# A change to a kernel

A Trainium2 kernel in raw Bass. Each change is traced through the code before it is run; then its result is given, and at the end why.

## The inputs

From the reference program:

~~~python
D_MODEL = 1024
BATCH = 1
SEQ = 256
DEPTH = 2
DEC_BATCH = 1
DEC_SEQ = 256
PAST_LEN = 128
GRID_W = 64
Q_BLOCK = 128
HEAD_DIM = 64
EPS = 1e-6
A_HEADS = 8
A_KV_HEADS = 2
A_GROUP = A_HEADS // A_KV_HEADS
A_WIDTH = A_HEADS * HEAD_DIM
A_KV_WIDTH = A_KV_HEADS * HEAD_DIM
ROT_FREQS = HEAD_DIM // 4
ROPE_THETA = 10000.0
B_HEADS = 4
B_V_DIM = 2 * HEAD_DIM
B_QK_WIDTH = B_HEADS * 2 * HEAD_DIM
B_WIDTH = B_HEADS * B_V_DIM
N_BRANCHES = 2
IN_COLS = A_WIDTH + 2 * A_KV_WIDTH + 2 * B_QK_WIDTH + B_WIDTH + N_BRANCHES * D_MODEL
REL_BUCKETS = 32
REL_MAX_DIST = 128
N_EXPERTS = 16
N_GROUPS = 4
EXPERTS_PER_GROUP = N_EXPERTS // N_GROUPS
TOP_K = 2
D_FF_EXPERT = 512
kernel_name = 'hybrid_gqa_diffattn_grouped_moe_encoder'
_drawn_inputs = setup_inputs
def setup_inputs(seed: int = 0) -> dict:
    key = jax.random.key(seed)
    ks = jax.random.split(key, 32)
    f32 = jnp.float32
    def nrm(k, shape, scale):
        return jax.random.normal(k, shape, f32) * scale
    return {
        'x_prompt': nrm(ks[0], (BATCH, SEQ, D_MODEL), 1.0),
        'x_sample': nrm(ks[1], (DEC_BATCH, DEC_SEQ, D_MODEL), 1.0),
        'c_prompt': nrm(ks[2], (BATCH, D_MODEL), 1.0),
        'c_sample': nrm(ks[3], (DEC_BATCH, D_MODEL), 1.0),
        'w_ada': nrm(ks[4], (DEPTH, D_MODEL, 6 * D_MODEL), 0.5 * D_MODEL ** -0.5),
        'b_ada': nrm(ks[5], (DEPTH, 6 * D_MODEL), 0.02),
        'norm_attn': 1.0 + nrm(ks[6], (DEPTH, D_MODEL), 0.02),
        'norm_ffn': 1.0 + nrm(ks[7], (DEPTH, D_MODEL), 0.02),
        'w_in': nrm(ks[8], (DEPTH, D_MODEL, IN_COLS), D_MODEL ** -0.5),
        'q_norm_a': 1.0 + nrm(ks[9], (DEPTH, HEAD_DIM), 0.02),
        'k_norm_a': 1.0 + nrm(ks[10], (DEPTH, HEAD_DIM), 0.02),
        'lambda_q1': nrm(ks[11], (DEPTH, HEAD_DIM), 0.1),
        'lambda_k1': nrm(ks[12], (DEPTH, HEAD_DIM), 0.1),
        'lambda_q2': nrm(ks[13], (DEPTH, HEAD_DIM), 0.1),
        'lambda_k2': nrm(ks[14], (DEPTH, HEAD_DIM), 0.1),
        'subln_b': 1.0 + nrm(ks[15], (DEPTH, B_V_DIM), 0.02),
        'rel_bias': nrm(ks[16], (REL_BUCKETS, B_HEADS), 0.5),
        'w_branch_a': nrm(ks[17], (DEPTH, A_WIDTH, D_MODEL), A_WIDTH ** -0.5),
        'w_branch_b': nrm(ks[18], (DEPTH, B_WIDTH, D_MODEL), B_WIDTH ** -0.5),
        'w_out': nrm(ks[19], (DEPTH, D_MODEL, D_MODEL), D_MODEL ** -0.5),
        'w_router': nrm(ks[20], (D_MODEL, N_EXPERTS), D_MODEL ** -0.5),
        'router_bias': nrm(ks[21], (N_EXPERTS,), 0.01),
        'w_gate': nrm(ks[22], (DEPTH, N_EXPERTS, D_MODEL, D_FF_EXPERT), D_MODEL ** -0.5),
        'w_up': nrm(ks[23], (DEPTH, N_EXPERTS, D_MODEL, D_FF_EXPERT), D_MODEL ** -0.5),
        'w_down': nrm(ks[24], (DEPTH, N_EXPERTS, D_FF_EXPERT, D_MODEL), D_FF_EXPERT ** -0.5),
        'final_norm': 1.0 + nrm(ks[25], (D_MODEL,), 0.02),
    }
def setup_inputs(seed=0):
    import zlib
    import numpy as np
    out = dict(_drawn_inputs(seed))
    spreads = {}
    factors = {'norm_attn': 3.598,
     'q_norm_a': 8.0,
     'k_norm_a': 5.418,
     'lambda_q1': 3.363,
     'lambda_k1': 3.605,
     'lambda_q2': 3.302,
     'lambda_k2': 3.561,
     'subln_b': 3.761,
     'final_norm': 2.797}
    for name, (base, spread) in spreads.items():
        noise = np.random.default_rng([zlib.crc32(name.encode()), seed]).standard_normal(out[name].shape)
        drawn = base * np.exp(spread * noise) if base else spread * noise
        out[name] = __import__('jax').numpy.asarray(drawn.astype(out[name].dtype))
    for name, factor in factors.items():
        out[name] = (out[name] * factor).astype(out[name].dtype)
    return out
~~~

## The kernel

This version passes the check below. Parts that the changes do not touch are left out, as marked.

~~~python
import math
from contextlib import ExitStack
import numpy as np
import concourse.bass as bass
from concourse import mybir
F32 = mybir.dt.float32
F32R = mybir.dt.float32r
I32 = mybir.dt.int32
ALU = mybir.AluOpType
ACT = mybir.ActivationFunctionType
AX = mybir.AxisListType.X
P = 128
D = 1024
KC = D // P
SEQ = 256
GROUPS = 2
TOK = SEQ * GROUPS
TT = TOK // P
DEPTH = 2
HD = 64
# ... lines 21 to 26 left out
NE = 16
# ... lines 28 to 34 left out
MAX_TILES = 2 * TOK // P + NE
TILE_ROWS = MAX_TILES * P
BUCKETS = 32
BIG = 1e30
CONST_COLS = {}
_at = 0
for _name, _n in (("ident", P), ("ones", P), ("bd64", P), ("rot", P), ("tri", P), ("cos", SEQ), ("sin", SEQ),
                  ("lower", EPG * EPG), ("tile_no", MAX_TILES), ("tile_at", MAX_TILES + 1), ("place", P),
                  ("expert_at", NE), ("later_at", NE), ("first_of", MAX_TILES),
                  ("tok_no", 2 * TOK // P), ("by_expert", NE), ("bucket", 512)):
    CONST_COLS[_name] = (_at, _n)
    _at += _n
CONST_W = _at
KEPT_W = CONST_COLS["bucket"][0]
RING = 6
ADA = MC * P // 512
# ... lines 51 to 63 left out
PARTS_BEFORE = 16
# ... lines 65 to 90 left out
def constants():
# ... lines 92 to 109 left out
    axis = np.where((i % HD) // 32 == 0, 0, 1)
# ... lines 111 to 118 left out
    bucket = np.where(rel > 0, 16, 0) + np.where(n < 8, n, np.minimum(large, 15))
# ... lines 120 to 134 left out
PERIODS = len(PAIRS)
# ... lines 136 to 263 left out
def build_trunk(nc, t_in, y_prompt, y_sample):
    layer_uses_of = [psum_uses(layer_uses(layer)) for layer in range(DEPTH)]
    layer_count = layer_uses_of[DEPTH - 1][1]
# ... lines 267 to 269 left out
    with ctx:
        def sb(name, shape, dt=F32):
            return ctx.enter_context(nc.sbuf_tensor(name, shape, dt))
        def sem(name):
# ... lines 274 to 279 stand in the diff
            hT = under.enter_context(nc.sbuf_tensor("hT", [P, KC, TOK], F32))
        w_lo = [sb(f"w_lo{s}", [P, 4096], F32R) for s in range(4)]
        w_hi = sb("w_hi", [P, W_BUFS, KC, P], F32R)
        x_hi = sb("x_hi", [P, KC, TOK], F32R)
        x_lo = sb("x_lo", [P, KC, TOK], F32R)
        xT = sb("xT", [P, KC, TOK])
        bias = sb("bias", [P, B_HEADS, 2, SEQ])
        rel_rows = bias[:, :, :, :].rearrange("p h t s -> p h (t s)")
        const = sb("const", [P, KEPT_W])
        with ExitStack() as under:
            zone = under.enter_context(nc.sbuf_tensor("zone", [P, 13 * 1024], F32))
# ... lines 291 to 293 left out
        def part(at, n):
            return z[:, at:at + n]
# ... lines 296 to 311 left out
        o_hi = {"ga": [part_r(11264 + 512 * c, TOK) for c in range(4)],
                "gb": [part_r((8192, 8704, 10240, 10752)[c], TOK) for c in range(4)]}
        o_lo = {"ga": [part_r(512 * c, TOK) for c in range(4)], "gb": [part_r(2048 + 512 * c, TOK) for c in range(4)]}
# ... lines 315 to 317 left out
        xg_lo = part_r(8192, 2048).rearrange("p (b c n) -> p b c n", b=2, c=KC)
        y_row = part(10240, 2048).rearrange("p (b d) -> p b d", b=2)
        aT_hi = part_r(12288, 512).rearrange("p (f n) -> p f n", f=FC)
# ... lines 321 to 326 stand in the diff
        relb = part(9216, 4)
        relb_wide = part(9220, 512).rearrange("p (h q) -> p h q", h=B_HEADS)
        bucket = part(9732, 512)
        x_square = part(12288, 1024)
        x_diag = part(11264, TOK).rearrange("p (t n) -> p t n", t=TT)
        x_rms = part(11776, 2 * TT).rearrange("p (i t) -> p i t", i=2)
        gate_rows = ring[1][:, 0:GROUPS * D].rearrange("p (g d) -> p g d", g=GROUPS)
        norm_row = ring[1][:, GROUPS * D:(GROUPS + 1) * D]
        gate_diag = ring[2][:, 0:GROUPS * D].rearrange("p (g c n) -> p g c n", g=GROUPS, c=KC)
        x_squares = ring[2][:, GROUPS * D:(GROUPS + 1) * D]
        with ExitStack() as under:
            tmp = under.enter_context(nc.sbuf_tensor("tmp", [P, 2, TOK], F32))
        br_hi = sb("br_hi", [P, 2, 4, P], F32R)
        root = sb("root", [P, 2, TOK])
        squares = root[:, :, SEQ:TOK]
        silu = tmp
        act_rows = root[:, 0, :]
        rstd = sb("rstd", [P, TOK])
# ... lines 345 to 362 left out
        ob_rms = sb("ob_rms", [P, 2, 2 * PERIODS])
# ... lines 364 to 368 left out
        logits = part(12288, TOK)
        tok_root2 = part(12800, TT)
        tok_rstd2 = part(12808, TT)
        spread_diag = part(8192, TOK).rearrange("p (t n) -> p t n", t=TT)
        beats = part(11392, 512).rearrange("p (i q a b) -> p i q a b", i=2, a=EPG, b=EPG)
        picked = part(11904, (TT + 1) * NE)
        rank = part(11984, (TT + 1) * NE)
# ... lines 376 to 381 stand in the diff
        reached = part(9216, 200).rearrange("p (m i) -> p m i", m=2 * TT)
        in_tile = part(9416, 192).rearrange("p (m i) -> p m i", m=2 * TT)
        at_place = part(4096, 1024).rearrange("p (m r) -> p m r", m=2 * TT)
        row_f = part(9608, 3 * MAX_TILES).rearrange("p (w i) -> p w i", w=3)
        row_i = sb("row_i", [P, 2, MAX_TILES], I32)
        row_now = sb("row_now", [P, 2, 2], I32)
        four = sb("four", [P, 4, TT])
        ends = sb("ends", [P, 2, 8 + NE])
        by_tile = zone[0:1, 10976:10976 + MAX_TILES * NE].rearrange("p (i e) -> p i e", i=MAX_TILES)
        plan_f = sb("plan_f", [1, 4 + MAX_TILES])
        plan_i = sb("plan_i", [1, 4 + MAX_TILES], I32)
# ... lines 393 to 398 left out
        def K(name, rows=P):
            at, n = CONST_COLS[name]
            return const[0:rows, at:at + n]
        names = ["mod_ready", "ada_rows", "x_hi_ready", "x_lo_ready", "w_hi_ready", "w_lo_ready",
                 "vaT_ready", "sq_ready", "sumsq_ready", "xn_ready", "h_ready_a", "h_ready_v", "qkb_ready",
                 "v_ready", "rope_in", "rope_done",                  "oa_ready", "ob_root", "got_weighed", "mix_ready", "ob_ready", "gate_ready", "m_ready", "br_hi_ready", "br_lo_ready",
# ... lines 405 to 409 left out
        S = {n: sem(n) for n in names}
# ... lines 411 to 415 left out
        w_landed = [[sem(f"w_landed{par}{k}") for k in range(3)] for par in range(2)]
        xg_landed = [sem(f"xg_landed{par}") for par in range(2)]
# ... lines 418 to 423 stand in the diff
        sp_passed = sem("sp_passed")
        passed = sem("passed")
# ... lines 426 to 430 left out
        part_used = sem("part_used")
# ... lines 432 to 436 left out
        y_ready = sem("y_ready")
        y_sent = [sem(f"y_sent{par}") for par in range(2)]
        y_stored = [sem(f"y_stored{par}") for par in range(2)]
# ... lines 440 to 443 left out
        in_rel = sem("in_rel")
# ... lines 445 to 470 left out
            def step(self, ins):
                ins.then_inc(self.handle, 1)
                self.n += 1
            def last(self):
                self.eng.wait_ge(self.handle, self.n)
# ... lines 476 to 483 left out
        def pairs_of(eng):
            eng.wait_ge(S["plan_ready"], 1)
            before = eng.value_load(plan_i[0:1, 0:1], min_val=0, max_val=(DEPTH - 1) * MAX_TILES // 2)
            rest = eng.value_load(plan_i[0:1, 2:3], min_val=NE // 2 - 1, max_val=MAX_TILES // 2 - 1)
# ... lines 488 to 499 left out
        def wait_h(eng, c):
            if c in SHIFT_ACT:
                eng.wait_ge(S["h_ready_a"], KC - len(SCALE_DVE) + SHIFT_ACT.index(c) + 1)
            else:
                eng.wait_ge(S["h_ready_v"], [k for k in range(KC) if k not in SHIFT_ACT].index(c) + 1)
        @block.sync
        def _(sp):
            def load(layer, b):
                dst = ring[SLOT[b]][:, :]
                if b.startswith("ada"):
                    src = t_in["w_ada"][layer:layer + 1, :, int(b[3:]) * 512:(int(b[3:]) + 1) * 512]\
                        .rearrange("o (p k) n -> p (o k) n", k=KC)
                    dst = dst.rearrange("p (k n) -> p k n", k=KC)
                elif b in W_IN:
                    at, n = W_IN[b]
                    src = t_in["w_in"][layer:layer + 1, :, at:at + n].rearrange("o (k p) n -> p (o k) n", p=P)
                    dst = dst[:, 0:KC * n].rearrange("p (k n) -> p k n", k=KC)
                elif b == "bra":
                    src = t_in["w_branch_a"][layer:layer + 1, :, :].rearrange("o (k p) n -> p (o k) n", p=P)
                    dst = dst.rearrange("p (k n) -> p k n", k=A_GROUP)
                elif b == "brb":
                    src = t_in["w_branch_b"][layer:layer + 1, :, :].rearrange("o (k p) n -> p (o k) n", p=P)
                    dst = dst.rearrange("p (k n) -> p k n", k=B_HEADS)
                else:
                    half = int(b[2:])
                    src = t_in["w_out"][layer:layer + 1, :, half * 512:(half + 1) * 512]\
# ... lines 526 to 534 stand in the diff
                                 y_dram.rearrange("(j t p) d -> p j t d", j=2, p=P)[:, :, t, :])\
                      .then_inc(got_rows[t], 16)
            for t in range(TT):
                x_in = t_in[("x_prompt", "x_sample")[t // 2]]
                sp.dma_start(got[0][:, t, :], x_in[0, (t % 2) * P:(t % 2 + 1) * P, :]).then_inc(in_x[t], 16)
            for layer in range(DEPTH):
                sp.wait_ge(planned, layer + 1)
                nc.sync.sem_inc(sp_passed, 1)
                before = sp.value_load(plan_i[0:1, 1:2], min_val=0, max_val=DEPTH * MAX_TILES // 2)
                for b in BLOCKS:
                    if not TURN[b]:
                        par = 0 if SLOT[b] in EXPERT_SLOTS[0] else 1
                        left = LAST_PARTS[par][EXPERT_SLOTS[par].index(SLOT[b])]
                        sp.wait_ge(part_used, before * 12 + PARTS_BEFORE - left)
# ... lines 549 to 554 stand in the diff
                for k, (name, s) in enumerate(zip(("w_gate", "w_up", "w_down"), EXPERT_SLOTS[0])):
                    sp.wait_ge(used[s], layer * SLOT_BLOCKS[s] + SLOT_BLOCKS[s])
                    sp.dma_start(ring[s][:, :].rearrange("p (k n) -> p k n", k=(KC, KC, FC)[k]),
                                 t_in[name][layer:layer + 1, 0, :, :].rearrange("o (k p) n -> p (o k) n", p=P))\
                      .then_inc(w_landed[0][k], 16)
                def load_weights(k, e, par):
                    name = ("w_gate", "w_up", "w_down")[k]
                    sp.dma_start(ring[EXPERT_SLOTS[par][k]][:, :].rearrange("p (k n) -> p k n", k=(KC, KC, FC)[k]),
                                 t_in[name][layer:layer + 1, e, :, :]
# ... lines 564 to 566 left out
                sp.wait_ge(used[s], layer * SLOT_BLOCKS[s] + SLOT_BLOCKS[s])
                load_weights(0, slice(1, 2), 1)
                load_weights(1, slice(1, 2), 1)
                sp.wait_ge(planned, layer + 2)
                nc.sync.sem_inc(sp_passed, 1)
                done_before = sp.value_load(plan_i[0:1, 0:1], min_val=0, max_val=(DEPTH - 1) * MAX_TILES // 2)
                rest = sp.value_load(plan_i[0:1, 2:3], min_val=NE // 2 - 1, max_val=MAX_TILES // 2 - 1)
                def expert_of(tile):
                    return sp.value_load(plan_i[0:1, bass.ds(tile + 4, 1)], min_val=0, max_val=NE - 1)
                sp.wait_ge(part_used, PARTS_BEFORE + done_before * 12 + 2)
                load_weights(2, slice(1, 2), 1)
                def expert(p, par):
                    at = (done_before + p) * 12 + 2 + 6 * par
                    e = expert_of(p * 2 + par + 2)
                    for k, after in enumerate((0, 2, 6)):
                        sp.wait_ge(part_used, PARTS_BEFORE + at + after)
                        load_weights(k, bass.ds(e, 1), par)
                with sp.Fori(0, rest) as p:
                    for par in range(2):
                        expert(p, par)
            sp.wait_ge(planned, DEPTH + 1)
            pairs = sp.value_load(plan_i[0:1, 1:2], min_val=0, max_val=DEPTH * MAX_TILES // 2)
            sp.wait_ge(part_used, pairs * 12 + PARTS_BEFORE - 12)
# ... lines 590 to 595 stand in the diff
                sp.dma_start(out[0, (t % 2) * P:(t % 2 + 1) * P, :], got[0][:, t, :]).then_inc(stored, 16)
            sp.wait_ge(stored, 16 * TT)
        @block.tensor
        def _(pe):
# ... lines 600 to 611 left out
            def in_group(key, n, first=False, before=0):
# ... lines 613 to 616 left out
                for k in range(KC):
                    if first:
                        pe.wait_ge(S["x_lo_ready"], before + k + 1)
# ... lines 620 to 622 left out
            def first_groups():
                for n, k in FIRST_GROUPS:
# ... lines 625 to 628 left out
                    if n % 2 == 0:
                        pe.wait_ge(S["x_lo_ready"], k + 1)
# ... lines 631 to 659 left out
            nc.tensor.sem_inc(part_used, PARTS_BEFORE)
# ... lines 661 to 698 left out
            for layer in range(DEPTH):
# ... lines 700 to 759 left out
                pe.wait_ge(S["v_ready"], 1)
# ... lines 761 to 772 left out
                def scores_b(k):
                    c, g = B_UNITS[k]
                    if k == 0:
                        pe.wait_ge(S["qkb_ready"], 8)
                        pe.wait_ge(S["v_ready"], 5)
# ... lines 778 to 926 left out
                def gate_or_up(k_, par, q, at, buffers=part_hi):
# ... lines 928 to 937 left out
                    ins.then_inc(part_used, 1)
                def down(par, q, at):
# ... lines 940 to 950 left out
                    ins.then_inc(part_used, 1)
# ... lines 952 to 957 left out
                def expert(p, par, last=False):
# ... lines 959 to 976 left out
                    pe.wait_ge(y_ready, n + 1)
                    down(par, (buf[d], 0), at + d)
                    down(par, (buf[d + 1], 1), at + d + 1)
                before, rest = pairs_of(pe)
# ... lines 981 to 1000 left out
            pe.wait_ge(y_ready, (before + rest) * 2 + 3)
# ... lines 1002 to 1007 left out
            for t in range(TT):
                pe.wait_ge(gated, t + 1)
                for half in range(2):
                    done(final_use, ("x_tok", t, half),
                         mm(bank[X_BANKS[t][half]][:, :], K("ident"), got[0][:, t, half * 512:(half + 1) * 512],
                            start=False, stop=True))
        @block.scalar
        def _(act):
            af = nc.scalar.activation
            act.dma_start(const[:, :], t_in["const"][:, 0:KEPT_W]).then_inc(in_const, 16)
            act.dma_start(cg[:, 0, :], t_in["c_prompt"].rearrange("o (p k) -> p (o k)", k=KC)).then_inc(in_c, 16)
            act.dma_start(cg[:, 1, :], t_in["c_sample"].rearrange("o (p k) -> p (o k)", k=KC)).then_inc(in_c, 16)
            act.dma_start(rows_in[0:96, 0, :], t_in["b_ada"].rearrange("l (m d) -> (l m) d", d=P)).then_inc(in_rows, 16)
            at = 0
            for name, n in (("norm_attn", 16), ("norm_ffn", 16)):
                act.dma_start(rows_in[at:at + n, 1, :], t_in[name].rearrange("l (c d) -> (l c) d", d=P))\
                    .then_inc(in_rows, 16)
                at += n
            act.dma_start(rows_in[32:34, 1, :], t_in["subln_b"]).then_inc(in_rows, 16)
            for at, name in ((34, "q_norm_a"), (36, "k_norm_a")):
                act.dma_start(rows_in[at:at + 2, 1, :].rearrange("l (two d) -> l two d", two=2),
                              t_in[name].rearrange("l (o d) -> l o d", o=1).to_broadcast([DEPTH, 2, HD]))\
                    .then_inc(in_rows, 16)
            act.dma_start(bucket[0:BUCKETS, :], t_in["const"][0:BUCKETS, KEPT_W:CONST_W]).then_inc(in_rel, 16)
            act.dma_start(relb[0:BUCKETS, :], t_in["rel_bias"]).then_inc(in_rel, 16)
            nc.scalar.sem_inc(silu_ready, 1)
            nc.scalar.sem_inc(y_ready, 1)
            for par in range(2):
                nc.scalar.sem_inc(y_stored[par], 16)
            for t in range(TT):
                act.wait_ge(in_x[t], 16)
                af(x_square, got[0][:, t, :], ACT.Square, accum_out=x_rms[:, 0, t:t + 1]).then_inc(x_mean, 1)
# ... lines 1040 to 1043 left out
            af(x_rms[:, 1, :], x_rms[:, 0, :], ACT.Sqrt, bias=eps[:, 0:1], scale=1.0 / D).then_inc(x_mean, 1)
# ... lines 1045 to 1066 left out
            def high_part(layer, n):
# ... lines 1068 to 1070 left out
                if c == 0 or n == QKV_GROUPS - 4:
                    wait_landed(act, layer, b)
                    nc.scalar.sem_inc(passed, 1)
# ... lines 1074 to 1079 left out
            def norm_split(layer):
                for what in SPLIT_ORDER:
# ... lines 1082 to 1094 left out
                    if c not in SCALE_DVE:
                        ins.then_inc(S["h_ready_a"], 1)
                        act.wait_ge(S["h_ready_a"], [k for k in range(KC) if k not in SCALE_DVE].index(c) + 1)
# ... lines 1098 to 1114 left out
            for layer in range(DEPTH):
                layer_use = layer_uses_of[layer][0]
                if layer:
                    nc.scalar.drain().then_inc(arrived, 1)
                    act.wait_ge(go, layer)
                    nc.scalar.sem_inc(passed, 1)
# ... lines 1121 to 1180 left out
                def branch_high(n):
# ... lines 1182 to 1184 left out
                    if j == 0:
                        wait_landed(act, layer, "br" + gate[1])
                        nc.scalar.sem_inc(passed, 1)
# ... lines 1188 to 1211 left out
                def values_b_out(k, own):
                    c, g = B_UNITS[k]
                    ps = wait_full(act, use, ("values_b", k))
                    for t in range(2):
                        af(squares[:, t, 0:P], ps[:, t * P:(t + 1) * P], ACT.Square, scale=inv_b[:, k % 2, 0, t:t + 1],
                           accum_out=ob_rms[:, 0, 2 * k + t:2 * k + t + 1]).then_inc(S["act_own"], 1)
# ... lines 1218 to 1305 left out
                def high(k, p, par, h, buf, at):
                    act.wait_ge(part_used, PARTS_BEFORE + at + 1 - len(part_hi))
# ... lines 1308 to 1320 left out
                def expert_begin(p, par, last=False):
# ... lines 1322 to 1325 left out
                    act.wait_ge(part_used, PARTS_BEFORE + at)
# ... lines 1327 to 1332 left out
                def expert_end(p, par, last=False):
# ... lines 1334 to 1342 left out
                    act.wait_ge(part_used, PARTS_BEFORE + at + (4 if ends_here else 6))
                    act.wait_ge(y_stored[par], (before + p) * 16 + 16)
                    for half in range(2):
                        ins = nc.scalar.copy(y_row[:, par, half * 512:(half + 1) * 512], bank[2 + half][:, :])
                    ins.then_inc(y_ready, 1)
# ... lines 1348 to 1356 left out
                nc.scalar.sem_inc(passed, 1)
                high(0, 0, 1, 0, 2, before * 12 + 4)
                expert_begin(0, 0)
                before, rest = pairs_of(act)
# ... lines 1361 to 1378 left out
            def tok_rms(t):
                for half in range(2):
                    ps = wait_full(act, final_use, ("x_tok", t, half))
                    af(x_squares[:, half * 512:(half + 1) * 512], ps[:, :], ACT.Square,
                       accum_out=four[:, half, t:t + 1]).then_inc(tok_squares, 1)
                act.wait_ge(tok_squares, 3 * t + 2)
                af(four[:, 2, t:t + 1], four[:, 0, t:t + 1], ACT.Identity, bias=eps[:, 0:1], scale=1.0 / D)\
                    .then_inc(tok_squares, 1)
                act.wait_ge(tok_squares, 3 * t + 3)
                af(four[:, 3, t:t + 1], four[:, 1, t:t + 1], ACT.Sqrt, bias=four[:, 2, t:t + 1], scale=1.0 / D)\
                    .then_inc(tok_root, 1)
            for t in range(TT):
                act.wait_ge(got_rows[t], DEPTH * 16)
                af(got[0][:, t, :], got[0][:, t, :], ACT.Identity, scale=gw[:, 0, t:t + 1])\
                    .then_inc(S["got_weighed"], 1)
                if t >= 2:
                    tok_rms(t - 2)
            for t in range(TT - 2, TT):
                tok_rms(t)
        @block.vector
        def _(dve):
            v = nc.vector
            own0 = Own(dve, zeroed)
# ... lines 1402 to 1409 left out
            def bias_table():
                dve.wait_ge(in_rel, 16 * 2)
                v.tensor_copy(relb_wide[0:BUCKETS, :, :],
                              relb[0:BUCKETS, :].unsqueeze(2).to_broadcast([BUCKETS, B_HEADS, P])).then_inc(set_bias, 1)
            def lam_products():
# ... lines 1415 to 1418 left out
                v.tensor_reduce(lam_s[:, 0, :, :], lam_pr, AX, ALU.add).then_inc(set_dve, 1)
# ... lines 1420 to 1458 left out
            def low_part(n):
                b, c = W_GROUPS[n]
                dve.wait_ge(S["w_hi_ready"], n + 1)
                v.tensor_tensor(group_view(w_lo[SLOT[b]], b, c), group_view(ring[SLOT[b]], b, c),
                                w_hi[:, n % W_BUFS, :, :].bitcast(F32), ALU.subtract).then_inc(S["w_lo_ready"], 1)
            def norm_scale(c):
                if c not in SCALE_DVE:
                    v.tensor_tensor(hT[:, c, :], xT[:, c, :], rstd[:, :], ALU.mult).then_inc(S["xn_ready"], 1)
# ... lines 1467 to 1472 left out
            def norm_low(c):
                dve.wait_ge(S["x_hi_ready"], c + 1)
                if c not in SCALE_DVE:
                    v.tensor_tensor(x_lo[:, c, :], hT[:, c, :], x_hi[:, c, :].bitcast(F32), ALU.subtract)\
                        .then_inc(S["x_lo_ready"], 1)
# ... lines 1478 to 1482 left out
                ins.then_inc(S["x_lo_ready"], 1)
# ... lines 1484 to 1504 left out
            def ada_finish(own, which, m0, m1):
# ... lines 1506 to 1511 left out
                own.step(v.scalar_tensor_tensor(mul1[:, which, :, :], mod[:, sc_:sc_ + KC, :], 1.0,
                                                cur[:, at:at + KC].unsqueeze(2).to_broadcast([P, KC, GROUPS]),
                                                ALU.add, ALU.mult))
# ... lines 1515 to 1521 left out
            def add_gated(use, key, j, which):
                ps = wait_full(dve, use, key)
                for g in range(GROUPS):
                    x = xT[:, j, g * SEQ:(g + 1) * SEQ]
                    ins = v.scalar_tensor_tensor(x, ps[:, g * SEQ:(g + 1) * SEQ],
                                                 mod[:, 3 * KC * which + 2 * KC + j, g:g + 1], x, ALU.mult, ALU.add)
                freed(ins, use, key)
# ... lines 1529 to 1535 stand in the diff
                    add_gated(use, ("back", c), c, 1)
                for n in range(1, W_BUFS):
                    low_part(n)
            for layer in range(DEPTH):
# ... lines 1540 to 1549 left out
                if layer == 0:
# ... lines 1551 to 1558 left out
                    own.step(v.tensor_copy(rstd[:, :], ps[:, :]))
                    own.last()
                    v.sem_inc(free[use[("sumsq", 0)][0]], 1)
# ... lines 1562 to 1568 stand in the diff
                    ada_sum(own, i)
                ada_finish(own, 0, 0, 4 * ADA_FIRST)
                if layer:
# ... lines 1572 to 1585 left out
                for q in QKV_ORDER:
# ... lines 1587 to 1612 left out
                    elif q == "turn_va" or q[:2] == "vb":
# ... lines 1614 to 1617 left out
                        v.sem_inc(S["v_ready"], 1)
# ... lines 1619 to 1622 left out
                def branch_low(n):
# ... lines 1624 to 1627 left out
                    v.tensor_tensor(w_lo[at][:, :].rearrange("p (k n) -> p k n", k=4)[:, :, cols],
                                    ring[at][:, :].rearrange("p (k n) -> p k n", k=4)[:, :, cols],
                                    br_hi[:, n % 2, :, :].bitcast(F32), ALU.subtract).then_inc(S["br_lo_ready"], 1)
# ... lines 1631 to 1726 left out
                def merged_low(c):
                    dve.wait_ge(S["x_hi_ready"], KC + c + 1)
                    v.tensor_tensor(x_lo[:, c, :], mT[:, c, :], x_hi[:, c, :].bitcast(F32), ALU.subtract)\
                        .then_inc(S["x_lo_ready"], 1)
                for n, (gate, y, j) in enumerate(steps):
# ... lines 1732 to 1745 left out
                    if y == "yb":
# ... lines 1747 to 1749 left out
                        v.tensor_tensor(mT[:, j, :], mT[:, j, :], root[:, j % 2, :], ALU.add)\
# ... lines 1751 to 1760 left out
                dve.wait_ge(S["root_ready"], 1)
                own.step(v.reciprocal(tok_rstd2, tok_root2))
# ... lines 1763 to 1768 stand in the diff
                v.sem_inc(free[use["spread2"][0]], 1)
                earlier = pairs_until(dve, layer)
                first_gate = EXPERT_SLOTS[0][0]
                def first_gate_low(h):
                    dve.wait_ge(part_hi_ready, earlier * 12 + h + 1)
                    cols = slice(h * 2048, (h + 1) * 2048)
                    v.tensor_tensor(w_low[first_gate][:, cols], ring[first_gate][:, cols], gate_hi_first[h].bitcast(F32),
                                    ALU.subtract).then_inc(part_lo_ready, 1)
# ... lines 1777 to 1779 left out
                own.step(v.tensor_tensor(biased[:, :, :], sc[:, :, :], rb[:, :].unsqueeze(1).to_broadcast([P, TT, NE]),
                                         ALU.add))
                own.last()
                quad = biased[:, :, :].rearrange("p t (g e) -> p (t g) e", e=EPG)
                sm = [small[:, i, :] for i in range(10)]
# ... lines 1785 to 1853 left out
                for t in range(TT):
                    v.tensor_scalar(in_first[:, t, :], K("place"), rank[:, t * NE:t * NE + 1],
                                    picked[:, t * NE:t * NE + 1], ALU.is_equal, ALU.mult).then_inc(S["first_ready"], 1)
# ... lines 1857 to 1871 left out
                end = ends[:, a, 8:8 + NE]
# ... lines 1873 to 1899 left out
                own.step(v.tensor_tensor(in_tile, in_tile, K("tok_no").unsqueeze(2).to_broadcast([P, 2 * TT, MAX_TILES]),
                                         ALU.mult))
# ... lines 1902 to 1919 left out
                def expert(p, par, last=False):
# ... lines 1921 to 1930 left out
                    dve.wait_ge(part_used, PARTS_BEFORE + at + 2)
# ... lines 1932 to 1985 left out
                for j in range(2):
                    own.step(v.tensor_reduce(gw[:, j, :], wide[:, 1 + j, :, :], AX, ALU.add))
                own.last()
                own.step(v.tensor_tensor(four[:, 1, :], gw[:, 0, :], gw[:, 1, :], ALU.add))
                own.last()
                own.step(v.reciprocal(four[:, 2, :], four[:, 1, :]))
                own.last()
# ... lines 1993 to 1998 stand in the diff
                    for par in range(2):
                        expert(p, par)
                for par in range(2):
                    expert(rest, par, last=True)
            dve.wait_ge(part_used, (before + rest) * 12 + (PARTS_BEFORE + 12 - 8))
            for g in range(GROUPS):
# ... lines 2005 to 2013 stand in the diff
                v.tensor_tensor(got[0][:, t, :], got[0][:, t, :], gate_rows[:, t // 2, :], ALU.mult).then_inc(gated, 1)
            def scaled_rows(t):
# ... lines 2016 to 2018 left out
                for half in range(2):
                    ps = wait_full(dve, final_use, ("x_tok", t, half))
                    cols = slice(half * 512, (half + 1) * 512)
# ... lines 2022 to 2027 stand in the diff
            gated_sum(3)
            for t in range(1, TT):
                scaled_rows(t)
        @block.gpsimd
        def _(pool):
            for v, name in enumerate(("lambda_q1", "lambda_k1", "lambda_q2", "lambda_k2")):
                pool.dma_start(lam_in[:, v, :, :].rearrange("p l d -> p (l d)"),
                               t_in[name].rearrange("l d -> (l d)").partition_broadcast(P)).then_inc(in_pool, 16)
            pool.dma_start(w_rout[:, :, :], t_in["w_router"].rearrange("(k p) e -> p k e", p=P)).then_inc(in_pool, 16)
            pool.dma_start(rb[:, :], t_in["router_bias"].partition_broadcast(P)).then_inc(in_pool, 16)
            for layer in range(DEPTH):
                if layer:
                    pool.wait_ge(go, layer)
                    nc.gpsimd.sem_inc(passed, 1)
                if layer == 0:
                    pool.wait_ge(rel_ready, 1)
                    pool.dma_start(rel_dram, rel_rows).then_inc(rel_out, 16)
                    pool.wait_ge(rel_out, 16)
                    for t in range(2):
# ... lines 2047 to 2052 stand in the diff
                def gather(par, index):
                    pool.indirect_dma_start(xg[:, par, :], None, h2_dram,
                                            bass.IndirectOffsetOnAxis(ap=index, axis=0),
                                            bounds_check=TOK - 1, oob_is_err=False).then_inc(xg_landed[par], 16)
                def scatter(par, index):
                    pool.indirect_dma_start(y_dram, bass.IndirectOffsetOnAxis(ap=index, axis=0), y_row[:, par, :],
                                            None, bounds_check=2 * TOK - 1, oob_is_err=False).then_inc(y_sent[par], 16)
                pool.wait_ge(S["index_ready"], 1)
                pool.wait_ge(h2_out, layer * (16 * TT) + 16 * TT)
                nc.gpsimd.sem_inc(passed, 1)
                gather(1, row_i[:, 0, 1:2])
                before, rest = pairs_of(pool)
                def index_of(which, tile, par):
                    now = row_now[:, which, par:par + 1]
                    nc.gpsimd.tensor_copy(now, row_i[:, which, bass.ds(tile, 1)]).then_inc(index_now, 1)
                    nc.gpsimd.drain()
                    return now
                def fetch(p, par):
                    pool.wait_ge(xgT_done, (before + p) * 2 + par + 1)
                    nc.gpsimd.sem_inc(passed, 1)
                    gather(par, index_of(0, p * 2 + par + 2, par))
                def send(p, par):
                    index = index_of(1, p * 2 + par, par)
                    pool.wait_ge(y_ready, (before + p) * 2 + par + 2)
                    nc.gpsimd.sem_inc(passed, 1)
                    scatter(par, index)
                def sent(p, par):
                    pool.wait_ge(y_sent[par], (before + p) * 16 + 16)
                    nc.gpsimd.sem_inc(y_stored[par], 16)
                fetch(0, 0)
                send(0, 0)
                with pool.Fori(0, rest - 1) as p:
                    fetch(p, 1)
                    sent(p, 0)
                    send(p, 1)
                    fetch(p + 1, 0)
                    sent(p, 1)
                    send(p + 1, 0)
                fetch(rest - 1, 1)
                sent(rest - 1, 0)
                send(rest - 1, 1)
                sent(rest - 1, 1)
# ... lines 2095 to 2101 stand in the diff
        "w_branch_b", "w_out", "w_router", "router_bias", "w_gate", "w_up", "w_down", "final_norm"]
def kernel(**inputs):
    import concourse.bacc as bacc
    from concourse.bass_utils import run_bass_kernel_spmd
    nc = bacc.Bacc("TRN2", target_bir_lowering=False, num_devices=1)
    arrays, t_in = {}, {}
    given = {name: np.ascontiguousarray(inputs[name]) for name in _INS}
    given["const"] = constants()
    for name, a in given.items():
        arrays[f"in_{name}"] = a
        t_in[name] = nc.dram_tensor(f"in_{name}", a.shape, mybir.dt.from_np(a.dtype), kind="ExternalInput").ap()
    outs = [nc.dram_tensor(f"out_{i}", (1, SEQ, D), F32, kind="ExternalOutput").ap() for i in range(2)]
    build_trunk(nc, t_in, *outs)
    r = run_bass_kernel_spmd(nc, [arrays], core_ids=[0])
    return tuple(r.results[0][f"out_{i}"] for i in range(2))
~~~

## The check

Each version is built for the chip and then run in the instruction-level simulator with its race detector on. The run must end, and the outputs must be finite and agree with the reference within bounds. A version can fail by a data race, a semaphore race, a deadlock, NaN or inf, wrong values, a read of memory that it has not written, or a refusal by the build. The simulator fills memory that was never written with NaN and refuses most reads of bytes that still belong to an earlier tile.

## Change 1, to the kernel above

~~~diff
--- before.py
+++ after.py
@@ -274,6 +274,7 @@
             return ctx.enter_context(nc.semaphore(name))
         h2_dram = nc.dram_tensor("rows_by_token", (TOK, D), F32, kind="Internal").ap()
         y_dram = nc.dram_tensor("y_by_choice", (2 * TOK, D), F32, kind="Internal").ap()
+        y_last = [nc.dram_tensor(f"y_of_last_tile{l}", (TOK, D), F32, kind="Internal").ap() for l in range(DEPTH)]
         rel_dram = nc.dram_tensor("bias_by_distance", (P, B_HEADS, 512), F32, kind="Internal").ap()
         with ExitStack() as under:
             ring = [under.enter_context(nc.sbuf_tensor(f"ring{s}", [P, 4096], F32)) for s in range(RING)]
@@ -321,6 +322,7 @@
         aT_lo = part_r(12800, 512).rearrange("p (f n) -> p f n", f=FC)
         got_both = part(0, 8192).rearrange("p (j t d) -> p j t d", j=2, t=TT)
         got = (part(0, 4096).rearrange("p (t d) -> p t d", t=TT), part(4096, 4096).rearrange("p (t d) -> p t d", t=TT))
+        got_last = part(8192, 4096).rearrange("p (t d) -> p t d", t=TT)
         rows_in = part(8192, 256).rearrange("p (b d) -> p b d", b=2)
         lam_in = part(8448, 512).rearrange("p (v l d) -> p v l d", v=4, l=DEPTH)
         lam_pr = part(8960, 256).rearrange("p (v l d) -> p v l d", v=2, l=DEPTH)
@@ -376,6 +378,7 @@
         order_in = part(12064, 64)
         first_two = part(12128, 64)
         gw = sb("gw", [P, 2, TT])
+        gw_last = ob_rms[:, 0, 0:TT]
         in_first = tmp[:, 1, :].rearrange("p (t n) -> p t n", t=TT)
         slots = part(11368, 2 * TT).rearrange("p (i t) -> p i t", i=2)
         slot_place = part(11376, 4 * TT).rearrange("p (i m) -> p i m", i=2)
@@ -418,6 +421,9 @@
         h2_out = sem("h2_out")
         index_now = sem("index_now")
         got_rows = [sem(f"got_rows{t}") for t in range(TT)]
+        last_rows = [sem(f"last_rows{t}") for t in range(TT)]
+        zero_set = sem("zero_set")
+        zero_out = sem("zero_out")
         arrived = sem("arrived")
         go = sem("go")
         planned = sem("planned")
@@ -526,9 +532,15 @@
                         .rearrange("o (k p) n -> p (o k) n", p=P)
                     dst = dst.rearrange("p (k n) -> p k n", k=KC)
                 sp.dma_start(dst, src).then_inc(landed[SLOT[b]], 16)
+            def load_last_back(pairs, layer):
+                sp.wait_ge(y_stored[1], pairs * 16 + 16)
+                nc.sync.sem_inc(sp_passed, 1)
+                for t in range(TT):
+                    sp.dma_start(got_last[:, t, :], y_last[layer - 1][t * P:(t + 1) * P, :]).then_inc(last_rows[t], 16)
             def load_rows_back(pairs, layer):
-                for par in range(2):
-                    sp.wait_ge(y_stored[par], pairs * 16 + 16)
+                sp.wait_ge(part_used, pairs * 12 + PARTS_BEFORE - 2)
+                sp.wait_ge(y_stored[0], pairs * 16 + 16)
+                sp.wait_ge(y_stored[1], pairs * 16)
                 nc.sync.sem_inc(sp_passed, 1)
                 for t in range(TT):
                     sp.dma_start(got_both[:, :, t, :],
@@ -549,6 +561,7 @@
                         nc.sync.sem_inc(sp_passed, 1)
                     if b == "qa" and layer:
                         load_rows_back(before, layer)
+                        load_last_back(before, layer)
                     if TURN[b]:
                         sp.wait_ge(used[SLOT[b]], layer * SLOT_BLOCKS[SLOT[b]] + TURN[b])
                     load(layer, b)
@@ -590,6 +603,7 @@
             nc.sync.sem_inc(sp_passed, 1)
             sp.dma_start(norm_row, t_in["final_norm"].partition_broadcast(P)).then_inc(in_norm_row, 16)
             load_rows_back(pairs, DEPTH)
+            load_last_back(pairs, DEPTH)
             for t in range(TT):
                 sp.wait_ge(y_rows, 2 * t + 2)
                 out = (y_prompt, y_sample)[t // 2]
@@ -1529,7 +1543,12 @@
             def combine(own, use, layer, nth):
                 for t in range(TT):
                     dve.wait_ge(S["got_weighed"], nth * TT + t + 1)
-                    v.scalar_tensor_tensor(got[0][:, t, :], got[1][:, t, :], gw[:, 1, t:t + 1], got[0][:, t, :],
+                    own.step(v.scalar_tensor_tensor(got[0][:, t, :], got[1][:, t, :], gw[:, 1, t:t + 1],
+                                                    got[0][:, t, :], ALU.mult, ALU.add))
+                for t in range(TT):
+                    dve.wait_ge(last_rows[t], layer * 16)
+                    own.last()
+                    v.scalar_tensor_tensor(got[0][:, t, :], got_last[:, t, :], gw_last[:, t:t + 1], got[0][:, t, :],
                                            ALU.mult, ALU.add).then_inc(S["mix_ready"], 1)
                 low_part(0)
                 for c in range(KC):
@@ -1562,7 +1581,6 @@
                     for c in range(1, KC, 2):
                         b, n = use[("back", c)]
                         dve.wait_ge(free[b], n + 1)
-                own.step(v.memset(by_tile[:, 0, :], 0.0))
                 own.step(v.tensor_copy(cur[:, :], params[:, layer, :]))
                 own.last()
                 for i in range(ADA_FIRST):
@@ -1763,6 +1781,7 @@
                 own.last()
                 v.tensor_tensor(spread_diag, K("ident").unsqueeze(1).to_broadcast([P, TT, P]),
                                 tok_rstd2.unsqueeze(2).to_broadcast([P, TT, P]), ALU.mult).then_inc(S["diag2_ready"], 1)
+                dve.wait_ge(zero_out, 16 * (2 + DEPTH) * TT)
                 norm_apply(own, wait_full(dve, use, "spread2"))
                 own.last()
                 dve.wait_ge(S["xn_ready"], KC + len(SHIFT_ACT))
@@ -1993,6 +2012,25 @@
                 for j in range(2):
                     own.step(v.tensor_tensor(gw[:, j, :], gw[:, j, :], four[:, 2, :], ALU.mult))
                 own.last()
+                def mask_last():
+                    own.step(v.tensor_scalar(sm[0][:, 0:1], end[:, NE - 1:NE], 0.5, NE / 2 - 0.75, ALU.mult, ALU.add))
+                    own.last()
+                    own.step(v.tensor_copy(sm[1][:, 0:1].bitcast(I32), sm[0][:, 0:1]))
+                    own.last()
+                    own.step(v.tensor_copy(sm[2][:, 0:1], sm[1][:, 0:1].bitcast(I32)))
+                    own.last()
+                    own.step(v.tensor_scalar(sm[0][:, 0:1], sm[2][:, 0:1], 2.0, 2.0, ALU.mult, ALU.add))
+                    own.last()
+                    own.step(v.tensor_scalar(sm[3][:, 0:2 * TT], slot_place[:, 0, :], sm[0][:, 0:1], None,
+                                             ALU.is_equal))
+                    own.last()
+                    weights = gw[:, :, :].rearrange("p j t -> p (j t)")
+                    own.step(v.tensor_tensor(sm[4][:, 0:2 * TT], weights, sm[3][:, 0:2 * TT], ALU.mult))
+                    own.last()
+                    own.step(v.tensor_tensor(weights, weights, sm[4][:, 0:2 * TT], ALU.subtract))
+                    own.step(v.tensor_tensor(gw_last, sm[4][:, 0:TT], sm[4][:, TT:2 * TT], ALU.add))
+                    own.last()
+                mask_last()
                 low(0, 1, 0, 2, before * 12 + 4)
                 before, rest = pairs_of(dve)
                 with dve.Fori(0, rest) as p:
@@ -2005,9 +2043,14 @@
                 for c in range(KC):
                     v.tensor_scalar(gate_diag[:, g, c, :], K("ident"), mod[:, 5 * KC + c, g:g + 1], None, ALU.mult)\
                         .then_inc(diag_ready, 1)
-            def gated_sum(t):
+            def choices_sum(t):
                 dve.wait_ge(S["got_weighed"], TT + t + 1)
                 own.step(v.scalar_tensor_tensor(got[0][:, t, :], got[1][:, t, :], gw[:, 1, t:t + 1], got[0][:, t, :],
+                                                ALU.mult, ALU.add))
+                own.last()
+            def gated_sum(t):
+                dve.wait_ge(last_rows[t], DEPTH * 16)
+                own.step(v.scalar_tensor_tensor(got[0][:, t, :], got_last[:, t, :], gw_last[:, t:t + 1], got[0][:, t, :],
                                                 ALU.mult, ALU.add))
                 own.last()
                 dve.wait_ge(gate_rows_ready, 2 * GROUPS)
@@ -2022,6 +2065,8 @@
                     v.scalar_tensor_tensor(got[0][:, t, cols], ps[:, :], four[:, 0, t:t + 1], norm_row[:, cols],
                                            ALU.mult, ALU.mult).then_inc(y_rows, 1)
             dve.wait_ge(in_norm_row, 16)
+            for t in range(TT):
+                choices_sum(t)
             for t in range(3):
                 gated_sum(t)
             scaled_rows(0)
@@ -2047,6 +2092,14 @@
                         src = bass.AP(tensor=rel_dram.tensor, offset=SEQ - 1 - t * P,
                                       ap=[[B_HEADS * 512 - 1, P], [512, B_HEADS], [1, SEQ]])
                         pool.dma_start(bias[:, :, t, :], src).then_inc(rel_back, 16)
+                    pool.wait_ge(S["x_lo_ready"], KC)
+                    nc.gpsimd.memset(hT[:, 0:2, :], 0.0).then_inc(zero_set, 1)
+                    pool.wait_ge(zero_set, 1)
+                    zeros = hT[:, 0:2, :].rearrange("p c t -> p (c t)")
+                    for to in [y_dram] + y_last:
+                        for t in range(to.shape[0] // P):
+                            pool.dma_start(to[t * P:(t + 1) * P, :], zeros).then_inc(zero_out, 16)
+                    pool.wait_ge(zero_out, 16 * (2 + DEPTH) * TT)
                 for t in range(TT):
                     pool.wait_ge(S["rows_ready"], TT + t + 1)
                     pool.dma_start(h2_dram[t * P:(t + 1) * P, :], rows_tok[:, t, :]).then_inc(h2_out, 16)
@@ -2095,7 +2148,11 @@
                 send(rest, 0)
                 sent(rest, 0)
                 nc.gpsimd.sem_inc(arrived, 1)
-                send(rest, 1)
+                index = index_of(0, rest * 2 + 1, 1)
+                pool.wait_ge(y_ready, (before + rest) * 2 + 3)
+                nc.gpsimd.sem_inc(passed, 1)
+                pool.indirect_dma_start(y_last[layer], bass.IndirectOffsetOnAxis(ap=index, axis=0), y_row[:, 1, :],
+                                        None, bounds_check=TOK - 1, oob_is_err=False).then_inc(y_sent[1], 16)
                 sent(rest, 1)
 _INS = ["x_prompt", "x_sample", "c_prompt", "c_sample", "w_ada", "b_ada", "norm_attn", "norm_ffn", "w_in", "q_norm_a",
         "k_norm_a", "lambda_q1", "lambda_k1", "lambda_q2", "lambda_k2", "subln_b", "rel_bias", "w_branch_a",
~~~

### Trace

1. Hunks in order.
- New DRAM `y_last`, one (512, 1024) tensor per layer.
- `got_last = part(8192, 4096)`, zone columns 8192 to 12288.
- `gw_last = ob_rms[:, 0, 0:TT]`.
- Semaphores `last_rows[t]`, `zero_set`, `zero_out`.
- SP: `load_last_back`, and looser waits in `load_rows_back`.
- SP: calls at `qa` of layer 1 and at the end.
- DVE `combine`: a second sum with `got_last`.
- DVE: `memset(by_tile[:, 0, :])` removed.
- DVE: wait on `zero_out` before `norm_apply`.
- DVE: `mask_last` on `gw`, `slot_place`, `end`, `sm`.
- DVE: `choices_sum` and a new `gated_sum`.
- Pool: memset of `hT[:, 0:2, :]`, then zero DMAs to `y_dram` and `y_last`.
- Pool: the last scatter goes to `y_last[layer]` by token index.

2. Zero DMA counts. `y_dram` has 1024 rows, so 8 DMAs; each `y_last` has 4, so 8 for two layers. Total 16 DMAs, 256 increments. The wait is `16 * (2 + DEPTH) * TT` = 16*4*4 = 256. Each DMA moves [128, 1024] from `zeros`, and `hT[:, 0:2, :]` is 2*512 = 1024 columns. The counts close.

3. Load counts. `y_stored[par]` starts at 16. After `pairs` pairs it is 16*pairs + 16. `load_rows_back` needs all of par 0 and all but the last of par 1 (`pairs * 16`). The omitted scatter goes to `y_last`, which `load_last_back` waits for in full. `last_rows[t]` gets 16 per layer, and the waits are `layer * 16` in layer 1 and `DEPTH * 16` at the end. These close.

4. Does the early load hit memory that is still used? `part_used >= pairs*12 + 14` leaves the last two parts outstanding, by the counting the two `down` calls of the last expert. The load writes zone columns 0 to 8192. The buffers those two parts use (`buf`, `part_hi`) are in left-out lines, so this stays open.

5. `got_last` against `y_row` (10240 to 12288) and `xg_lo` (8192 to 10240). The last scatter reads `y_row[:, 1, :]`, and `load_last_back` waits for its `y_stored[1]`. That store follows `y_ready`, which follows the last `part_used` increments, so the PE reads of `xg_lo` are over. Closed.

6. `by_tile` sits at 10976 to 11360, inside `got_last`. Its memset stood at the head of the layer, where it could meet the incoming rows. `o_hi["gb"][3]` covers 10752 to 11264 and is written by attention after that memset, so row 0 of `by_tile` (10976 to 10992) did not keep its zeros until planning anyway. The removal takes nothing that survived.

7. `mask_last`. `end*0.5 + 7.25` gives 7.25, 7.75, 8.25 for end = 0, 1, 2, which round to 7, 8, 8. That is the `rest` for 16, 17 and 18 tiles. The compare value is 2*rest + 2 while the last tile is 2*rest + 1; whether `slot_place` counts from one is in left-out lines. `slot_place` at 11376 lies in `y_row[:, 1, :]`, but ACT writes that only after PE has used parts made by DVE work that follows `mask_last`. Each dependent step has `own.last()`. The two final steps both read `sm[4]` and write disjoint places. `gw_last` shares `ob_rms`, written again by ACT in `values_b_out` only after the layer's `combine` has fed the projections. Closed apart from the index base.

8. The last scatter. A tile holds one expert, so a token occurs in it once, and the mask moves its weight from `gw` to `gw_last`. Rows of `y_dram` not written hold zeros or finite rows of layer 0, with weight 0. What padding slots hold in `row_i[:, 0]` is left out.

9. The Pool memset: whose bytes are `hT[:, 0:2, :]`? `ring` and `hT` are entered in `under`, whose block closes before `w_lo = [sb(...)]`. The pair takes 6*16 KiB + 16 KiB = 112 KiB, with `hT` at 96 to 112 KiB from the base. `w_lo` alone is 64 KiB, and the zone is 52 KiB. With no sharing, 112 + 64 + 52 = 228 KiB already passes the 224 KiB partition, and the Trainium skill (SBUF page) leaves about 208 KiB usable. The freed space must therefore be reused.

10. Placement after the close. `w_lo` takes 0 to 64 KiB, on top of `ring[0..3]`. `w_hi` takes W_BUFS*4 KiB, then come `x_hi` (16), `x_lo` (16) and `xT` (16). W_BUFS is in a left-out line. With W_BUFS = 4, `w_hi` is 64 to 80, `x_hi` 80 to 96, `x_lo` 96 to 112: exactly `hT`. With 8, `x_hi` would cover `hT`, and `v.tensor_tensor(x_lo[:, c, :], hT[:, c, :], x_hi[:, c, :].bitcast(F32), ALU.subtract)` would subtract a value from itself. With 0 to 64 KiB filled by `w_lo`, smaller counts put `xT` on `hT`, and `hT` is written from `xT` while the residual must live on. The fitting layout is the in-place subtraction: `x_lo` is `hT`. The same pattern makes `w_lo[s]` the in-place difference of `ring[s]`.

11. Is the memset then ordered against readers of `x_lo`? Pool runs `pool.wait_ge(S["x_lo_ready"], KC)`, which is 8, then `nc.gpsimd.memset(hT[:, 0:2, :], 0.0)`. The increment to 8 says DVE has written the last low chunk of the first norm. That is the moment at which the readers begin: PE waits `pe.wait_ge(S["x_lo_ready"], k + 1)` in `first_groups` and `before + k + 1` in `in_group`, and uses the low parts for every projection group. Pool's earlier waits (`rel_ready`, `rel_out`) concern the bias table only and say nothing of PE's later reads of `x_lo`. No increment by PE stands between the wait and the memset.

12. Effect by hand. Chunks 0 and 1 of `x_lo` (the same 4 KiB per partition) are read by PE for later groups of q, k and v while Pool writes zeros. Then 16 DMAs read these bytes until `zero_out` reaches 256; DVE's wait on it before `norm_apply` comes only at the second norm. Meanwhile `merged_low` writes `x_lo[:, c, :]` once `x_hi_ready` reaches KC + c + 1, with no printed wait on `zero_out`. That is a second unordered pair.

13. Deadlock check. Pool's wait for 8 on `x_lo_ready` is met by the first norm, which needs nothing from Pool after `rel_back`. DVE's wait on `zero_out` is met without later DVE work. No cycle is seen.

14. Weighing. Counts, masks and stores hold, with open points at the part buffers and the tile base. The fault that comes first is the Pool memset of `hT`, whose bytes by the placement are the live `x_lo` that PE reads unordered. Wrong values would follow from lost low parts, but the race detector is expected to meet the overlap first. The remaining doubt is the unseen W_BUFS and the allocator's placement. The forecast is a data race.

Verdict before the run: it fails with a data race (chance of passing: 13 in 100).

### Result

The version failed with a data race.

~~~text
RaceCondition: Single-core race (core 0)
WRITE(hT) without proper synchronization with prior op READ(x_lo) which is PE instruction #131, but this WRITE is only synchronized with PE instructions through #90.
Prior Instruction I-677 :  PE Matmult out=[dt.float32@bank3_set:[[512, 128], [1, 512]]] in=[dt.float32r@x_lo_set+512:[[4096, 128], [1, 512]], dt.float32r@w_hi_set+3200:[[4096, 128], [1, 128]]] start_tensor_calc=False stop_tensor_calc=False tile_size=(128, 128) tile_position=(0, 0) 
Current Instruction I-10395 :  PL Memset wait:S[x_lo_ready]>=8 out=[dt.float32@hT_set:[[4096, 128], [1, 1024]]] mode=Const constant=0  update:S[zero_set]++1
~~~

## Trying a fix

Steps 10 to 12 found it. The stride 4096 of `w_hi_set` gives W_BUFS = 4, so `hT` is `x_lo`: PE instruction #131 reads chunk 1, while Pool's wait orders its Memset only through #90. The zeros must leave before the first norm fills `hT`, with DVE waiting for `zero_out`; this covers `merged_low` too.

~~~diff
--- before.py
+++ after.py
@@ -1576,4 +1576,5 @@
                     param_columns()
                     ps = wait_full(dve, use, ("sumsq", 0))
+                    dve.wait_ge(zero_out, 16 * (2 + DEPTH) * TT)
                     own.step(v.tensor_copy(rstd[:, :], ps[:, :]))
                     own.last()
@@ -1782,5 +1783,4 @@
                 v.tensor_tensor(spread_diag, K("ident").unsqueeze(1).to_broadcast([P, TT, P]),
                                 tok_rstd2.unsqueeze(2).to_broadcast([P, TT, P]), ALU.mult).then_inc(S["diag2_ready"], 1)
-                dve.wait_ge(zero_out, 16 * (2 + DEPTH) * TT)
                 norm_apply(own, wait_full(dve, use, "spread2"))
                 own.last()
@@ -2081,4 +2081,11 @@
             pool.dma_start(w_rout[:, :, :], t_in["w_router"].rearrange("(k p) e -> p k e", p=P)).then_inc(in_pool, 16)
             pool.dma_start(rb[:, :], t_in["router_bias"].partition_broadcast(P)).then_inc(in_pool, 16)
+            nc.gpsimd.memset(hT[:, 0:2, :], 0.0).then_inc(zero_set, 1)
+            pool.wait_ge(zero_set, 1)
+            zeros = hT[:, 0:2, :].rearrange("p c t -> p (c t)")
+            for to in [y_dram] + y_last:
+                for t in range(to.shape[0] // P):
+                    pool.dma_start(to[t * P:(t + 1) * P, :], zeros).then_inc(zero_out, 16)
+            pool.wait_ge(zero_out, 16 * (2 + DEPTH) * TT)
             for layer in range(DEPTH):
                 if layer:
@@ -2093,12 +2100,4 @@
                                       ap=[[B_HEADS * 512 - 1, P], [512, B_HEADS], [1, SEQ]])
                         pool.dma_start(bias[:, :, t, :], src).then_inc(rel_back, 16)
-                    pool.wait_ge(S["x_lo_ready"], KC)
-                    nc.gpsimd.memset(hT[:, 0:2, :], 0.0).then_inc(zero_set, 1)
-                    pool.wait_ge(zero_set, 1)
-                    zeros = hT[:, 0:2, :].rearrange("p c t -> p (c t)")
-                    for to in [y_dram] + y_last:
-                        for t in range(to.shape[0] // P):
-                            pool.dma_start(to[t * P:(t + 1) * P, :], zeros).then_inc(zero_out, 16)
-                    pool.wait_ge(zero_out, 16 * (2 + DEPTH) * TT)
                 for t in range(TT):
                     pool.wait_ge(S["rows_ready"], TT + t + 1)
~~~

Memset and zero DMAs now need nothing from other engines, and DVE fills `rstd`, which the first norm needs, only after `zero_out` reaches 256. So the first printed writes of `hT` follow the zero reads, and no cycle arises. A left-out setup line might use those bytes earlier. The larger risk is step 4: the load at `PARTS_BEFORE - 2` may meet the last two parts, likely in zone columns 0 to 8192. Padding indices also stay open. Chance of passing: 58 in 100.

The patched version deadlocked.

~~~text
DeadlockException: Deadlock detected!
simulate(): machine quiescent with 50 timeline(s) still parked — deadlock:
  core 0 I-10330: parked on SemWait { wait: SyncWait { sync_type: semaphore, id: 118, ant_name: Some("got_weighed"), wait_mode: sem_ge_imm, wait_value: Some(8), wait_reg: None }, receive_overhead_ns: 7 }
  core 0 I-10332: parked on DeviceAcquire { device: Engine { engine: DVE, component: WAIT_STAGE }, role: OTHER, parts: DeviceParts { mask: 65535, mode: 0 } }
  core 0 I-10885: parked on DeviceAcquire { device: Engine { engine: PE, component: WAIT_STAGE }, role: OTHER, parts: DeviceParts { mask: 65535, mode: 0 } }
  core 0 I-10898: parked on SemWait { wait: SyncWait { sync_type: semaphore, id: 96, ant_name: Some("barrier_Pool_Activation_PE_DVE_SP_gather"), wait_mode: sem_ge_imm, wait_value: Some(4), wait_reg: None }, receive_overhead_ns: 8 }
[cut]
~~~

### A second try, on top of the first

The race on `hT` is gone; a second fault that it hid now shows. DVE is parked on `got_weighed` at 8. Layer 1's `combine` accounts for 4, so 8 is `TT + t + 1` for t = 3: `choices_sum(3)`. The change runs all four `choices_sum` before any `gated_sum`. ACT weighs rows 0, 1 and 2, which makes 7, and then enters `tok_rms(0)` before it weighs row 3. That needs `("x_tok", 0, half)` full, which PE produces only after `gated` reaches 1, an increment at the end of `gated_sum(0)`, behind the parked wait. The cycle is DVE, ACT, PE, DVE. A repair has to keep DVE's third-row limit from before the change: `choices_sum(3)` belongs directly before `gated_sum(3)`. Moving it leaves ACT's loop and its bank order alone. The message is cut after four timelines.

~~~diff
--- before.py
+++ after.py
@@ -2066,9 +2066,10 @@
                                            ALU.mult, ALU.mult).then_inc(y_rows, 1)
             dve.wait_ge(in_norm_row, 16)
-            for t in range(TT):
+            for t in range(3):
                 choices_sum(t)
             for t in range(3):
                 gated_sum(t)
             scaled_rows(0)
+            choices_sum(3)
             gated_sum(3)
             for t in range(1, TT):
~~~

DVE needs `got_weighed` only at 7 before `gated_sum(0)` to `gated_sum(2)`. These release PE, ACT finishes `tok_rms(0)` and weighs row 3, and the count 8 arrives. The wait order is again that of the kernel before the change. The simulation reached the final sums without reporting a race at the early loads, so the risk of step 4 has shrunk. What remains is wrong values: padding indices in the last scatter and the tile base that `mask_last` compares. Chance of passing: 83 in 100.

The patched version passed the check.

The run confirms both repairs together in the simulator; it was not run on a chip. The patch cures both faults and keeps the change's aim. It gives up the overlap of the zero DMAs with the work from the first norm on. "The zeros must leave before the first norm fills `hT`" is too strict: the memset could also wait for the last PE read of those bytes, if their next write then waited for `zero_out`. "A repair has to keep DVE's third-row limit" is false: ACT could weigh every row before any `tok_rms`. So is "again that of the kernel before the change": DVE now needs `got_weighed` 7, not 5, before `gated` 1.

## Why change 1 failed

The first rule, from the message, is that a write must be ordered after the earlier reads of its bytes; a count raised by the instruction that filled them does not order the reads that follow the filling. Before the change no printed Pool instruction wrote `hT`, so Pool needed no such order. The patched version sends the zeros before the bytes hold anything that the norm made.

The second rule is that a wait may not stand ahead of an increment which the wait itself needs. Before the change each wait for `got_weighed` in the final sums stood inside its own `gated_sum(t)`, and `gated_sum(3)` came after `gated_sum(0)`, so DVE could raise `gated` while row 3 was still unweighed.

A chip is exposed to the overlap too: the Trainium skill's architecture overview calls unsynced concurrent access to the same memory a real hazard. Not run.

The trace in hindsight. The forecast was right. Steps 10 and 11 decided it: the shared bytes, and a wait that orders the writer but not the readers.

Step 13 is false: "No cycle is seen". The deadlock that the first try met is the cycle that this step missed: `choices_sum(3)` waits ahead of `gated_sum(0)`. The second try removes it.

Step 11's "the moment at which the readers begin" is false: `k + 1` admits chunk 0 at 1.

Step 12's `merged_low` overlap was not run by itself; in the patched version DVE waits for `zero_out` before the first norm, which closes it. The message settles W_BUFS as 4. Steps 4, 7 and 8 rest partly on left-out lines; the patched version passed with those parts of the change unaltered.

To carry over. When a change borrows a buffer allocated in a closed scope, work out which later tensor holds those bytes, and either finish with them before that tensor is filled, or order the borrowing after that tensor's last read and the next fill after the borrowing. When a loop is split so that all its waits come first, check that the other engine can raise them all without a result from the later part.
